# A change to a kernel

A Trainium2 kernel in raw Bass for eight cores. Each change is traced through the code before it is run; then its result is given, and at the end why.

## The inputs

From the reference program:

~~~python
D_MODEL = 1024
BATCH = 8
SEQ = 4096
DEPTH = 1
HEAD_DIM = 128
HEADS_PER_GROUP = 4
DILATED_GROUPS = ((128, 1), (512, 4), (2048, 16))
N_GROUPS = 3
N_ATTN_HEADS = N_GROUPS * HEADS_PER_GROUP
ATTN_WIDTH = N_ATTN_HEADS * HEAD_DIM
ATTN_OUT_WIDTH = HEADS_PER_GROUP * HEAD_DIM
BLOCK = 128
CONV_WIDTH = D_MODEL
CONV_K = 3
D_FF = 4 * D_MODEL
N_MOD = 6
IN_COLS = 3 * ATTN_WIDTH + 3 * CONV_WIDTH + 2 * D_MODEL
EPS = 1e-6
NEG_INF = -1e30
kernel_name = "hybrid_dilated_attn_shortconv_gated_block"
def setup_inputs(seed: int = 0) -> dict:
    key = jax.random.key(seed)
    ks = jax.random.split(key, 16)
    f32 = jnp.float32
    nrm = lambda k, shape, s: jax.random.normal(k, shape, f32) * s
    return {
        "x": jax.random.normal(ks[0], (BATCH, SEQ, D_MODEL), f32),
        "c": jax.random.normal(ks[1], (BATCH, D_MODEL), f32),
        "w_ada": nrm(ks[2], (DEPTH, D_MODEL, N_MOD * D_MODEL), D_MODEL ** -0.5),
        "b_ada": nrm(ks[3], (DEPTH, N_MOD * D_MODEL), 0.01),
        "g_norm_mix": 1.0 + nrm(ks[4], (DEPTH, D_MODEL), 0.02),
        "w_in": nrm(ks[5], (DEPTH, D_MODEL, IN_COLS), D_MODEL ** -0.5),
        "b_gate": nrm(ks[6], (DEPTH, 2 * D_MODEL), 0.01),
        "conv_w": nrm(ks[7], (DEPTH, CONV_K, CONV_WIDTH), CONV_K ** -0.5),
        "w_branch_attn": nrm(ks[8], (DEPTH, ATTN_OUT_WIDTH, D_MODEL), ATTN_OUT_WIDTH ** -0.5),
        "w_branch_conv": nrm(ks[9], (DEPTH, CONV_WIDTH, D_MODEL), CONV_WIDTH ** -0.5),
        "w_out": nrm(ks[10], (DEPTH, D_MODEL, D_MODEL), D_MODEL ** -0.5),
        "g_norm_mlp": 1.0 + nrm(ks[11], (DEPTH, D_MODEL), 0.02),
        "w_mlp_in": nrm(ks[12], (DEPTH, D_MODEL, D_FF), D_MODEL ** -0.5),
        "w_mlp_out": nrm(ks[13], (DEPTH, D_FF, D_MODEL), D_FF ** -0.5),
        "g_norm_final": 1.0 + nrm(ks[14], (D_MODEL,), 0.02),
    }
~~~

## The kernel

This version passes the check below. Parts that the changes do not touch are left out, as marked.

~~~python
import numpy as np
import concourse.bass as bass
import concourse.mybir as mybir
from concourse.alu_op_type import AluOpType as ALU
from concourse.bass_utils import run_bass_kernel_spmd
F32 = mybir.dt.float32
BF16 = mybir.dt.bfloat16
AF = mybir.ActivationFunctionType
D = 1024
S = 4096
NT = S // 128
KC = D // 128
DFF = 4096
IN_COLS = 9728
EPS = 1e-6
DIL = (1, 4, 16)
N_HEADS = 12
ENGS = ('pe', 'act', 'dve', 'pool', 'sp')
QSEMS = {'sp': 24, 'pool': 8, 'act': 8}
NEG = -30000.0
ROWB = 207 * 1024
CELL = 64
class Op:
    __slots__ = ('eng', 'fn', 'deps', 'is_dma', 'signal', 'rank', 'sem', 'cnt', 'prev', 'idx')
class Prog:
    def __init__(self):
        self.ops = {e: [] for e in ENGS}
        self.last = {}
        self.users = {}
        self.seen = {}
    def cells(self, a):
# ... lines 32 to 38 left out
        got = self.seen.get(key)
# ... lines 40 to 43 left out
        dims = [(s * es, n) for s, n in key[2][1:]]
# ... lines 45 to 53 left out
        got = tuple(sorted(out))
        self.seen[key] = got
        return got
    def add(self, eng, fn, reads=(), writes=(), rk=(), wk=(), is_dma=False, extra=()):
        op = Op()
        op.eng = eng
# ... lines 60 to 103 left out
    def emit(self, nc):
# ... lines 105 to 116 left out
        psem = {e: nc.alloc_semaphore('prog_' + e) for e in ('pe', 'act', 'dve', 'pool')}
        for q in ENGS:
# ... lines 119 to 121 left out
            sems = [nc.alloc_semaphore('dma_%s_%d' % (q, i)) for i in range(n_s)]
# ... lines 123 to 133 left out
        def emit_eng(e, E):
            known = {}
            def need(waits, d, pec):
                if d.is_dma:
                    key, val = d.sem, d.cnt
                else:
                    if d.eng == 'pe' and pec:
                        return
                    key, val = psem[d.eng], d.rank
                    assert val > 0
                k = id(key)
                if k not in waits or waits[k][1] < val:
                    waits[k] = (key, val)
            for op in prog.ops[e]:
                waits = {}
                pec = (e == 'pe' and not op.is_dma)
                for d in op.deps:
                    need(waits, d, pec)
                if op.is_dma and op.prev is not None:
                    need(waits, op.prev, False)
                for k, (sem, val) in waits.items():
                    if known.get(k, 0) >= val:
                        continue
                    E.wait_ge(sem, val)
                    known[k] = val
                if op.fn is None:
                    continue
                ins = op.fn(E)
                if op.is_dma:
                    ins.then_inc(op.sem, 16)
                elif op.signal:
                    ins.then_inc(psem[e], 1)
# ... lines 166 to 181 left out
class Builder:
    def __init__(self):
        nc = self.nc = bass.Bass('TRN2', target_bir_lowering=False)
        self.P = Prog()
        self.big = nc.alloc_sbuf_tensor('big', [128, ROWB // 4], F32)
        self.ps = [nc.alloc_psum_tensor('ps%d' % b, [128, 512], F32) for b in range(8)]
        self.stores = []
        self.bank = 0
    def din(self, name, shape, dt=F32):
        return self.nc.dram_tensor(name, list(shape), dt, kind='ExternalInput').ap()
    def dint(self, name, shape, dt):
        return self.nc.dram_tensor(name, list(shape), dt, kind='Internal').ap()
    def f32(self, kb, n, parts=128):
        o = int(kb * 1024)
        assert o % 64 == 0 and o + 4 * n <= ROWB, (kb, n)
        return self.big[0:parts, o // 4: o // 4 + n]
    def bf16(self, kb, n, parts=128):
        o = int(kb * 1024)
        assert o % 64 == 0 and o + 2 * n <= ROWB, (kb, n)
        return self.big[0:parts, o // 4: o // 4 + n // 2].bitcast(BF16)
    def psf(self, b):
        return self.ps[b][:, :]
    def psb(self, b):
        return self.ps[b][:, :].bitcast(BF16)
    def next_bank(self):
        b = self.bank % 8
        self.bank += 1
        return b
    def mm(self, out, lhsT, rhs, start, stop):
        return self.P.add('pe', lambda E: E.matmul(out, lhsT=lhsT, rhs=rhs, start=start, stop=stop),
                          reads=[lhsT, rhs], writes=[out])
    def tr(self, out, in_, identity):
        return self.P.add('pe', lambda E: E.transpose(out=out, in_=in_, identity=identity),
                          reads=[in_, identity], writes=[out])
    def act(self, out, in_, func, bias=None, scale=None, accum=None):
        kw = {}
        rd = [in_]
        wr = [out]
        if bias is not None:
            kw['bias'] = bias
            rd.append(bias)
        if scale is not None:
            kw['scale'] = scale
            if not isinstance(scale, float):
                rd.append(scale)
        if accum is not None:
            kw['accum_out'] = accum
            wr.append(accum)
        return self.P.add('act', lambda E: E.activation(out=out, in_=in_, func=func, **kw), reads=rd, writes=wr)
    def tt(self, eng, out, a, b, op):
        return self.P.add(eng, lambda E: E.tensor_tensor(out=out, in0=a, in1=b, op=op), reads=[a, b], writes=[out])
    def ts(self, eng, out, a, s1, s2, op0, op1=None):
        rd = [a] + [s for s in (s1, s2) if s is not None and not isinstance(s, float)]
        kw = {} if op1 is None else {'op1': op1}
        return self.P.add(eng, lambda E: E.tensor_scalar(out=out, in0=a, scalar1=s1, scalar2=s2, op0=op0, **kw),
                          reads=rd, writes=[out])
    def stt(self, eng, out, a, s, b, op0, op1):
        rd = [a, b] + ([] if isinstance(s, float) else [s])
        return self.P.add(eng, lambda E: E.scalar_tensor_tensor(out=out, in0=a, scalar=s, in1=b, op0=op0, op1=op1),
                          reads=rd, writes=[out])
    def cp(self, eng, out, a):
        return self.P.add(eng, lambda E: E.tensor_copy(out=out, in_=a), reads=[a], writes=[out])
    def memset(self, eng, out, v):
        return self.P.add(eng, lambda E: E.memset(out, v), writes=[out])
    def dma(self, q, out, in_, rk=(), wk=(), store=False, after=()):
        o = self.P.add(q, lambda E: E.dma_start(out=out, in_=in_), reads=[in_], writes=[out], rk=rk, wk=wk,
                       is_dma=True, extra=after)
        if store:
            self.stores.append(o)
        return o
    def load_cols(self, out, w, c0, n, after=()):
        return self.dma('pool', out, w[:, c0:c0 + n].rearrange('(k p) n -> p k n', p=128), after=after)
def front(B, io, C):
    P = B.P
    hT, idb, ones32, modc, onesc = C['hT'], C['idb'], C['ones32'], C['modc'], C['ones32'][:, 0:1]
    ring = [B.f32(68.5 + 8 * i, 2048) for i in range(3)]
    accm = B.f32(92.5, 2048)
    wv = [B.bf16(100.5 + 8 * i, 8 * 512).rearrange('p (k n) -> p k n', k=8) for i in range(3)]
    xt = [B.f32(k, D) for k in (124.5, 128.5, 140.5, 144.5, 156.5, 160.5)]
    xn = [B.bf16(172.5 + 2 * i, D) for i in range(4)]
    bb = B.f32(192.5, 512)
    junk = B.bf16(194.5, D)
    vst = [B.bf16(196.5 + i, 512) for i in range(6)]
    gst = B.f32(203.5, 512)
    id32 = B.f32(206, 128)
    n = {'x': 0, 'v': 0, 'st': 0, 'e': 0}
    def load_x(t):
        if t < 8:
            for i in range(4):
                r = t * 512 + i * 128
                B.dma('sp', xt[(t * 4 + i) % 6], io['x'][r:r + 128, :])
    B.dma('sp', C['c_sb'], io['ccol'])
    B.dma('sp', id32, io['ident'])
    load_x(0)
    def ada_load(p, k):
        B.dma('sp', ring[(p * 8 + k) % 3], io['w_ada'][k * 128:(k + 1) * 128, p * 2048:(p + 1) * 2048])
    def ada(p, k):
        w, c = ring[(p * 8 + k) % 3], C['cact'][:, k:k + 1]
        if k == 0:
            return B.ts('dve', accm, w, c, None, ALU.mult)
        return B.stt('dve', accm, w, c, accm, ALU.mult, ALU.add)
    for k in range(3):
        ada_load(0, k)
    B.dma('sp', C['bcol'], io['bcol'])
    B.dma('sp', C['gcol'], io['gcol'])
    B.dma('sp', C['bgate'], io['bgate'])
    B.dma('sp', C['convw'], io['convw'])
    B.cp('dve', idb, id32)
    B.memset('dve', C['onesb'], 1.0)
    B.memset('dve', ones32, 1.0)
    B.act(C['c_sig'], C['c_sb'], AF.Sigmoid)
    B.tt('dve', C['cact'], C['c_sb'], C['c_sig'], ALU.mult)
    def stats(t):
        st = C['stat'][t]
        tiles = [xt[(t * 4 + i) % 6] for i in range(4)]
        for i in range(4):
            B.act(junk, tiles[i], AF.Square, accum=st[:, i:i + 1])
        B.ts('dve', st[:, 0:4], st[:, 0:4], 1.0 / D, EPS, ALU.mult, ALU.add)
        B.act(st[:, 4:8], st[:, 0:4], AF.Sqrt)
        P.add('dve', lambda E: E.reciprocal(out=st[:, 8:12], in_=st[:, 4:8]), reads=[st[:, 4:8]],
              writes=[st[:, 8:12]])
        for i in range(4):
            B.ts('dve', xn[i], tiles[i], st[:, 8 + i:9 + i], None, ALU.mult)
    def flip(t, kp):
        b = B.next_bank()
        for kk in range(2):
            k = kp * 2 + kk
            for i in range(4):
                c0 = kk * 512 + i * 128
                B.tr(B.psb(b)[:, c0:c0 + 128], xn[i][:, k * 128:(k + 1) * 128], idb)
        if t == 0:
            B.act(hT[:, t, kp * 2:kp * 2 + 2, :], B.psb(b).rearrange('p (k t) -> p k t', k=2), AF.Copy)
            return
        for kk in range(2):
            k = kp * 2 + kk
            B.act(hT[:, t, k, :], B.psb(b)[:, kk * 512:(kk + 1) * 512], AF.Identity,
                  bias=modc[:, 8 + k:9 + k], scale=modc[:, k:k + 1])
    stats(0)
    for kp in range(4):
        flip(0, kp)
    for k in range(8):
        o = ada(0, k)
        if k + 3 < 8:
            ada_load(0, k + 3)
        if k == 1:
            B.load_cols(wv[0], io['w_in'], 3072, 512, after=[o])
        if k == 3:
            C['load_w'](0, after=[o])
    load_x(1)
    for p in (1, 2):
        B.load_cols(wv[p], io['w_in'], 3072 + p * 512, 512, after=[o])
    b = B.next_bank()
    pm = B.psf(b)
    for k in range(16):
        B.mm(pm[:, k:k + 1], accm[:, k * 128:(k + 1) * 128], onesc, True, True)
    B.tt('dve', modc[:, 8:16], pm[:, 0:8], C['bcol'][:, 0:8], ALU.add)
    B.tt('dve', modc[:, 0:8], pm[:, 8:16], C['bcol'][:, 8:16], ALU.add)
    B.stt('dve', modc[:, 0:8], modc[:, 0:8], 1.0, C['gcol'][:, 0:8], ALU.add, ALU.mult)
    for k in range(8):
        B.ts('dve', hT[:, 0, k, :], hT[:, 0, k, :], modc[:, k:k + 1], modc[:, 8 + k:9 + k], ALU.mult, ALU.add)
    def gate_rows(v, col0):
        for half in range(2):
            hs = slice(half * 512, (half + 1) * 512)
            b = B.next_bank()
            B.mm(B.psf(b), ones32, accm[:, col0 + half * 512:col0 + (half + 1) * 512], True, True)
            m0 = (2 if v == 0 else 5) * D + half * 512
            B.dma('sp', bb, io['b_ada'][0:1, m0:m0 + 512].partition_broadcast(128))
            B.tt('dve', gst, B.psf(b), bb, ALU.add)
            B.dma('sp', io['gbd'][v][:, hs], gst, wk=[('gbd', v, half)])
    def sums(col0):
        b = B.next_bank()
        for k in range(8):
            B.mm(B.psf(b)[:, k:k + 1], accm[:, col0 + k * 128:col0 + (k + 1) * 128], onesc, True, True)
        return B.psf(b)[:, 0:8]
    def end_pass(p):
        if p == 1:
            gate_rows(0, 0)
            B.tt('dve', modc[:, 24:32], sums(1024), C['bcol'][:, 24:32], ALU.add)
        else:
            B.tt('dve', modc[:, 16:24], sums(0), C['bcol'][:, 32:40], ALU.add)
            B.stt('dve', modc[:, 16:24], modc[:, 16:24], 1.0, C['gcol'][:, 8:16], ALU.add, ALU.mult)
            gate_rows(1, 1024)
    def value(t, g, i):
        b = B.next_bank()
        for k in range(8):
            B.mm(B.psf(b), hT[:, t, k, i * 128:(i + 1) * 128], wv[g][:, k, :], k == 0, k == 7)
        s = vst[n['v'] % 6]
        n['v'] += 1
        if n['v'] % 2:
            B.cp('dve', s, B.psf(b))
        else:
            B.act(s, B.psf(b), AF.Copy)
        r = t * 512 + i * 128
        B.dma('sp', io['vd'][g][r:r + 128, :], s, wk=[('vd', g, t, i)])
    late = [(p, k) for p in (1, 2) for k in range(8)]
    for p, k in late[:3]:
        ada_load(p, k)
    done = 0
    for t in range(8):
        groups = [(g, i) for g in range(3) for i in range(4)]
        for q, (g, i) in enumerate(groups):
            value(t, g, i)
            if q == 3 and t < 7:
                stats(t + 1)
                load_x(t + 2)
            if q == 4:
                C['load_v0'](t)
            if q in (5, 6) and t < 7:
                if done < 16 and not (t == 0 and q == 5):
                    p, k = late[done]
                    ada(p, k)
                    if done + 3 < 16:
                        ada_load(*late[done + 3])
                    done += 1
                    if k == 7:
                        end_pass(p)
            if q == 1 and 1 <= t and done < 16:
                p, k = late[done]
                ada(p, k)
                if done + 3 < 16:
                    ada_load(*late[done + 3])
                done += 1
                if k == 7:
                    end_pass(p)
            if q >= 8 and t < 7:
                flip(t + 1, q - 8)
        for u in C['qk'](0, t):
            u(B.next_bank)
        if t >= 2:
            B.dma('sp', io['hTd'][t], hT[:, t], wk=[('hTd', t)])
    assert done == 16, done
class Attention:
    def __init__(self, B, io, C):
        self.B, self.io, self.C = B, io, C
        self.acc = B.f32(100.5, 2 * S).rearrange('p (c t) -> p c t', c=2)
        self.q = [B.bf16(132.5, S), B.bf16(140.5, S)]
        self.k = [B.bf16(148.5, S), B.bf16(156.5, S)]
        self.v = [B.bf16(164.5 + 8 * i, S).rearrange('p (b e) -> p b e', b=32) for i in range(2)]
        self.w = [B.bf16(182.5 + 4 * i, 8 * 256).rearrange('p (k m n) -> p k m n', k=8, m=2) for i in range(2)]
        self.bias = [B.f32(190.5 + 2 * i, 512) for i in range(2)]
        self.sb = [B.f32(194.5 + 2 * i, 512) for i in range(3)]
        self.p = [B.bf16(200.5 + i, 512) for i in range(3)]
        self.heads = [(0, 0), (0, 2), (0, 1)] + [(j, g) for j in range(1, 4) for g in (2, 1, 0)]
        self.fill = 0
    def fill_bank(self):
        self.fill += 1
        return 5 + self.fill % 3
    def load_w(self, hi, after=()):
        j, g = self.heads[hi]
        for m in range(2):
            self.B.load_cols(self.w[hi % 2][:, :, m, :], self.io['w_in'], m * 1536 + (4 * g + j) * 128, 128, after)
    def load_bias(self, hi):
        j, g = self.heads[hi]
        self.B.dma('sp', self.bias[hi % 2], self.io['abias'][4 * g + j])
    def load_v0(self, t):
        src = self.io['vd'][0][t * 512:(t + 1) * 512, 0:128].rearrange('(n p) e -> p n e', p=128)
        self.B.dma('sp', self.v[0][:, 4 * t:4 * t + 4, :], src, rk=[('vd', 0, t, i) for i in range(4)])
    def load_v(self, hi):
        j, g = self.heads[hi]
        d = DIL[g]
        nb = 32 // d
        dst = self.v[hi % 2].rearrange('p (r n) e -> p r n e', r=d)
        src = self.io['vd'][g][:, j * 128:(j + 1) * 128].rearrange('(n p r) e -> p r n e', p=128, r=d)
        rk = [('vd', g, t, i) for t in range(8) for i in range(4)]
        if d == 4:
            for r in range(d):
                self.B.dma('sp', dst[:, r], src[:, r], rk=rk)
        else:
            for n in range(nb if d == 16 else 1):
                if d == 16:
                    self.B.dma('sp', dst[:, :, n, :], src[:, :, n, :], rk=rk)
                else:
                    self.B.dma('sp', dst[:, 0], src[:, 0], rk=rk)
    def qk(self, hi, t, kdve=False):
        B = self.B
        j, g = self.heads[hi]
        d = DIL[g]
        ws = hi % 2
        def unit(m):
            def u(bank):
                b = bank()
                for k in range(8):
                    B.mm(B.psf(b), self.w[ws][:, k, m, :], self.C['hT'][:, t, k, :], k == 0, k == 7)
                src = B.psf(b).rearrange('p (m r) -> p r m', r=d)
                dst = (self.q, self.k)[m][ws].rearrange('p (r l) -> p r l', r=d)
                dst = dst[:, :, t * (512 // d):(t + 1) * (512 // d)]
                if m == 0:
                    B.act(dst, src, AF.Copy, scale=float(128 ** -0.5))
                elif kdve:
                    B.cp('dve', dst, src)
                else:
                    B.act(dst, src, AF.Copy)
            return u
        return [unit(0), unit(1)]
    def order(self, g):
        if g == 1:
            return [r * 8 + 2 * m for m in range(4) for r in range(4)]
        return list(range(0, 32, 2))
    def scores(self, hi, pm):
        B = self.B
        j, g = self.heads[hi]
        nb = 32 // DIL[g]
        ws = hi % 2
        qb = self.order(g)[pm]
        s0 = 1 if qb % nb == 0 else 0
        s = (hi * 16 + pm) % 3
        sc = B.psf(s)
        q, k = ((lambda i, n=1, a=a: a[:, i * 128:(i + n) * 128]) for a in (self.q[ws], self.k[ws]))
        if s0 == 0:
            B.mm(sc[:, 0:128], k(qb - 1), q(qb), True, True)
        B.mm(sc[:, 128:384], k(qb), q(qb, 2), True, True)
        B.mm(sc[:, 384:512], k(qb + 1), q(qb + 1), True, True)
        v = slice(s0 * 128, 512)
        B.tt('dve', self.sb[s][:, v], sc[:, v], self.bias[ws][:, v], ALU.add)
        B.act(self.p[s][:, v], self.sb[s][:, v], AF.Exp)
    def pv(self, hi, pm):
        B = self.B
        j, g = self.heads[hi]
        d = DIL[g]
        nb = 32 // d
        v = self.v[hi % 2]
        qb = self.order(g)[pm]
        s0 = 1 if qb % nb == 0 else 0
        gp = hi * 16 + pm
        pb = B.psf(3 + gp % 2)
        p = self.p[gp % 3]
        p4 = p.rearrange('p (b t q) -> p b t q', b=2, t=2)
        ones = self.C['onesb']
        B.mm(pb[:, 0:256], v[:, qb, :], p[:, 128:384], True, False)
        if s0 == 0:
            B.mm(pb[:, 0:128], v[:, qb - 1, :], p[:, 0:128], False, False)
        B.mm(pb[:, 128:256], v[:, qb + 1, :], p[:, 384:512], False, True)
        if s0 == 0:
            B.mm(pb[:, 256:512], ones, p4[:, :, 0, :], True, False)
            B.mm(pb[:, 256:512], ones, p4[:, :, 1, :], False, True)
        else:
            B.mm(pb[:, 256:512], ones, p4[:, :, 1, :], True, False)
            B.mm(pb[:, 384:512], ones, p[:, 256:384], False, True)
        r, m = divmod(qb, nb)
        st = r + d * 128 * m
        av = self.acc[:, :, st: st + 255 * d + 1: d]
        pvv = pb.rearrange('p (c t) -> p c t', c=2)
        if hi % 3 == 0:
            B.act(av, pvv, AF.Copy)
        else:
            B.tt('dve', av, pvv, av, ALU.add)
    def finalize(self, j, p0, p1):
        B = self.B
        for p in range(p0, p1):
            sl = slice(p * 512, (p + 1) * 512)
            den = self.acc[:, 1, sl]
            B.act(den, den, AF.Ln)
            B.act(den, den, AF.Exp, scale=-1.0)
            B.tt('dve', self.C['oT'][:, j, sl], self.acc[:, 0, sl], den, ALU.mult)
    def run(self, last_fill):
        pre = self.C['precast']
        for hi in range(12):
            j, g = self.heads[hi]
            if hi == 0:
                self.load_w(1)
                self.load_bias(0)
            if hi + 1 < 12:
                self.load_bias(hi + 1)
                self.load_v(hi + 1)
                units = [u for t in range(8) for u in self.qk(hi + 1, t, hi % 3 == 0)]
            else:
                units = last_fill()
            if hi + 2 < 12:
                self.load_w(hi + 2)
            for _ in range(8):
                if pre:
                    pre.pop(0)()
            self.scores(hi, 0)
            self.scores(hi, 1)
            ui = 0
            for pm in range(16):
                if pm + 2 < 16:
                    self.scores(hi, pm + 2)
                tgt = ((pm + 1) * len(units) + 15) // 16
                while ui < tgt:
                    units[ui](self.fill_bank)
                    ui += 1
                self.pv(hi, pm)
                if hi % 3 == 2:
                    if g == 0 and pm % 2 == 1:
                        self.finalize(j, pm // 2, pm // 2 + 1)
                    if g == 1 and pm % 4 == 3:
                        self.finalize(j, pm // 4 * 2, pm // 4 * 2 + 2)
        assert not pre
class Tail:
    def __init__(self, B, io, C):
        self.B, self.io, self.C = B, io, C
        self.wc = [B.bf16(k, 8 * 384).rearrange('p (k m n) -> p k m n', k=8, m=3) for k in (180.5, 20.5, 26.5)]
        self.hc = [B.bf16(4.5 + 8 * i, 8 * 512).rearrange('p (k t) -> p k t', k=8) for i in range(2)]
        self.yT = B.bf16(40.5, 8 * 512).rearrange('p (k t) -> p k t', k=8)
        self.ccs = [B.f32(k, 512) for k in (48.5, 203.5)]
        self.ub = [B.f32(50.5 + 2 * i, 512) for i in range(2)]
        self.z = [B.f32(54.5 + 2.0625 * i, 514) for i in range(2)]
        g0 = (132.5, 148.5, 164.5)
        self.wg = [B.bf16(k, 28 * 128).rearrange('p (k n) -> p k n', k=28) for k in g0]
        self.wo = B.bf16(100.5, 8 * D).rearrange('p (k n) -> p k n', k=8)
        self.mrg = B.bf16(116.5, 8 * 512).rearrange('p (k t) -> p k t', k=8)
        self.h2s = B.bf16(124.5, 8 * 512).rearrange('p (k t) -> p k t', k=8)
        self.xt = [B.f32(k, D) for k in (139.5, 143.5, 155.5, 159.5)]
        self.xn = [B.bf16(171.5 + 2 * i, D) for i in range(4)]
        self.sa = [B.f32(32.5 + 2 * i, 512) for i in range(2)]
        self.sb = [B.f32(186.5 + 2 * i, 512) for i in range(2)]
        self.tm = [B.f32(36.5 + 2 * i, 512) for i in range(2)]
        self.g1b = B.f32(190.5, D)
        self.junk = B.bf16(196.5, D)
        at = (58.625, 20.5, 48.5, 4.5, 12.5, 40.5, 28.5, 180.5)
        self.w1 = [B.bf16(k, 8 * 512).rearrange('p (k n) -> p k n', k=8) for k in at]
        at = (100.5, 108.5, 116.5, 124.5, 132.5, 140.5, 148.5, 156.5)
        self.w2 = [B.bf16(k, 4 * D).rearrange('p (a n) -> p a n', a=4) for k in at]
        self.fT = B.bf16(68.5, 32 * 512).rearrange('p (j t) -> p j t', j=32)
        self.h2 = [B.bf16(k, 8 * 512).rearrange('p (k t) -> p k t', k=8) for k in (199.0, 164.5)]
        self.xo = [B.f32(172.5 + 4 * i, D) for i in range(2)]
        self.gfb = B.f32(36.5, D)
        self.g2b = B.f32(190.5, D)
        self.rl = [B.f32(k, 512) for k in (56.5, 188.5)]
        self.n = {'conv': 0, 'gate': 0, 'tm': 0, 'st': 0, 'rl': 0, 'cl': 0, 'gl': 0}
        self.carry = C['carry']
    def load_conv(self):
# ... lines 605 to 607 left out
        self.n['cl'] += 1
        self.B.dma('sp', self.wc[i % 3], self.io['wcb'][i % 8], rk=[('wcb', i % 8, m) for m in range(3)])
    def load_gate(self):
        i = self.n['gl']
        if i >= 64:
            return
        self.n['gl'] += 1
        self.B.dma('sp', self.wg[i % 3], self.io['wgb'][i % 8], rk=[('wgb', i % 8, m) for m in range(4)])
    def load_h(self, t):
        if 2 <= t < 8:
            self.B.dma('sp', self.hc[t % 2], self.io['hTd'][t], rk=[('hTd', t)])
    def load_x(self, t):
        for i in range(4):
            r = t * 512 + i * 128
            self.B.dma('sp', self.xt[i], self.io['x'][r:r + 128, :])
    def load_w1(self, j):
        self.B.dma('sp', self.w1[j], self.io['w1b'][:, j * 512:(j + 1) * 512].rearrange('(k p) n -> p k n', p=128),
                   rk=[('w1b', k) for k in range(8)])
    def load_w2(self, j):
        self.B.dma('sp', self.w2[j], self.io['w2b'][j * 512:(j + 1) * 512, :].rearrange('(a p) n -> p a n', p=128),
                   rk=[('w2b', j)])
    def conv_units(self, t):
        B, C = self.B, self.C
        units = []
        for c in range(8):
            def first(bank, c=c):
                s = self.n['conv'] % 2
                w = self.wc[self.n['conv'] % 3]
                b = bank()
                for k in range(8):
                    B.mm(B.psf(b), w[:, k, 1, :], self.hc[t % 2][:, k, :], k == 0, k == 7)
                B.act(self.ccs[s], B.psf(b), AF.Copy)
            def second(bank, c=c):
                s = self.n['conv'] % 2
                w = self.wc[self.n['conv'] % 3]
# ... lines 643 to 652 left out
                if t < 7:
                    B.cp('pool', cr, z[:, 512:514])
            def third(bank, c=c):
                s = self.n['conv'] % 2
                w = self.wc[self.n['conv'] % 3]
# ... lines 658 to 668 left out
    def gate(self, t, f):
        B, C = self.B, self.C
        w = self.wg[self.n['gate'] % 3]
        s = self.n['gate'] % 2
        self.n['gate'] += 1
        h = self.hc[t % 2]
        ts = slice(t * 512, (t + 1) * 512)
        for k0, bias, dst in ((12, C['bgate'][:, f:f + 1], self.sa[s]), (20, C['bgate'][:, 8 + f:9 + f], self.sb[s])):
            b = B.next_bank()
            for k in range(8):
                B.mm(B.psf(b), w[:, k0 + k, :], h[:, k, :], k == 0, k == 7)
            B.act(dst, B.psf(b), AF.Sigmoid, bias=bias)
        b = B.next_bank()
        for k in range(4):
            B.mm(B.psf(b), w[:, k, :], C['oT'][:, k, ts], k == 0, k == 3)
        B.tt('dve', self.tm[s], B.psf(b), self.sa[s], ALU.mult)
        b = B.next_bank()
        for k in range(8):
            B.mm(B.psf(b), w[:, 4 + k, :], self.yT[:, k, :], k == 0, k == 7)
        B.tt('dve', self.sb[s], B.psf(b), self.sb[s], ALU.mult)
        B.tt('pool', self.mrg[:, f, :], self.tm[s], self.sb[s], ALU.add)
        self.load_gate()
    def square(self, src, col):
        self.B.act(self.junk, src, AF.Square, accum=col)
    def rstd(self, st, n):
        B = self.B
# ... lines 695 to 700 left out
        st = self.C['stat'][self.n['st'] % 32]
        self.n['st'] += 1
        return st
    def out(self, t, i):
        B = self.B
        x = self.xt[i]
        for half in range(2):
            hs = slice(half * 512, (half + 1) * 512)
            b = B.next_bank()
            for f in range(8):
                B.mm(B.psf(b), self.mrg[:, f, i * 128:(i + 1) * 128], self.wo[:, f, hs], f == 0, f == 7)
            tm = self.tm[self.n['tm'] % 2]
            self.n['tm'] += 1
            B.tt('dve', tm, B.psf(b), self.g1b[:, hs], ALU.mult)
            B.tt('dve', x[:, hs], tm, x[:, hs], ALU.add)
        r = t * 512 + i * 128
        B.dma('sp', self.io['x1s'][r:r + 128, :], x, wk=[('x1s', t, i)])
        if i == 0:
            self.sums = self.next_stat()
        self.square(x, self.sums[:, i:i + 1])
        if i == 3:
            rs = self.rstd(self.sums, 4)
            for n in range(4):
                B.ts('dve', self.xn[n], self.xt[n], rs[:, n:n + 1], None, ALU.mult)
    def flip(self, t):
        B, C = self.B, self.C
        for kp in range(4):
            b = B.next_bank()
            for kk in range(2):
                k = kp * 2 + kk
                for i in range(4):
                    c0 = kk * 512 + i * 128
                    B.tr(B.psb(b)[:, c0:c0 + 128], self.xn[i][:, k * 128:(k + 1) * 128], C['idb'])
            for kk in range(2):
                k = kp * 2 + kk
                B.act(self.h2s[:, k, :], B.psb(b)[:, kk * 512:(kk + 1) * 512], AF.Identity,
                      bias=C['modc'][:, 24 + k:25 + k], scale=C['modc'][:, 16 + k:17 + k])
        B.dma('sp', self.io['h2d'][t], self.h2s, wk=[('h2d', t)])
    def load_h2(self, t):
        if t < 8:
            self.B.dma('sp', self.h2[t % 2], self.io['h2d'][t], rk=[('h2d', t)])
    def mlp_in(self, t, j):
        B = self.B
# ... lines 744 to 755 left out
    def mlp_out(self, t, i):
        B = self.B
        q = t * 4 + i
        x = self.xo[q % 2]
        for half in range(2):
# ... lines 761 to 768 left out
        st = self.next_stat()
        self.square(x, st[:, 0:1])
        rs = self.rstd(st, 1)
        B.stt('dve', x, x, rs, self.gfb, ALU.mult, ALU.mult)
        B.dma('sp', self.io['out'][q * 128:(q + 1) * 128, :], x, store=True)
        self.load_xo(q + 2)
    def before(self):
# ... lines 776 to 781 left out
        return self.conv_units(0)
    def run(self):
        B, io = self.B, self.io
        B.dma('sp', self.g1b, io['gbd'][0], rk=[('gbd', 0, 0), ('gbd', 0, 1)])
        for k in range(8):
            B.dma('pool', self.wo[:, k, :], io['w_out'][k * 128:(k + 1) * 128, :])
        self.load_w1(0)
        for f in range(8):
            self.gate(0, f)
        for t in range(1, 8):
            self.load_x(t - 1)
            for u in self.conv_units(t):
                u(B.next_bank)
            if t == 7:
                self.load_h2(0)
                for j in (3, 1, 2):
                    self.load_w1(j)
            for i in range(4):
                self.out(t - 1, i)
            if t < 7:
                self.load_h(t + 1)
            for f in range(8):
                self.gate(t, f)
                if f == 1:
                    self.flip(t - 1)
        self.load_x(7)
        for j in (4, 5, 6, 7):
            self.load_w1(j)
        for j in range(4):
            self.mlp_in(0, j)
        for i in range(4):
            self.out(7, i)
        for j in range(4, 8):
            self.mlp_in(0, j)
        self.flip(7)
        for j in range(8):
            self.load_w2(j)
        B.dma('sp', self.g2b, io['gbd'][1], rk=[('gbd', 1, 0), ('gbd', 1, 1)])
        B.dma('sp', self.gfb, io['gvec'][0:1, 2 * D:3 * D].partition_broadcast(128))
        self.load_xo(0)
        self.load_xo(1)
        for j in range(8, 32):
            self.mlp_in(0, j)
        for t in range(8):
            self.load_h2(t + 1)
            if t:
                for j in range(32):
                    self.mlp_in(t, j)
            for i in range(4):
                self.mlp_out(t, i)
def build_program():
    B = Builder()
    io = {}
    for name, shape in (('x', [S, D]), ('ccol', [128, 8]), ('w_ada', [D, 6 * D]), ('b_ada', [1, 6 * D]),
                        ('gvec', [1, 3 * D]), ('bcol', [128, 48]), ('gcol', [128, 24]), ('w_in', [D, IN_COLS]), ('bgate', [128, 16]), ('convw', [128, 24]),
                        ('w_ba', [512, D]), ('w_bc', [D, D]), ('w_out', [D, D]), ('w1', [D, DFF]),
                        ('w2', [DFF, D]), ('abias', [N_HEADS, 128, 512]), ('ident', [128, 128])):
        io[name] = B.din(name, shape)
    io['out'] = B.nc.dram_tensor('out', [S, D], F32, kind='ExternalOutput').ap()
    for name, shape, dt in (('x1s', [S, D], F32), ('gbd', [2, 128, D], F32), ('w1b', [D, DFF], BF16),
                            ('w2b', [DFF, D], BF16), ('vd', [3, S, 512], BF16), ('hTd', [8, 128, 8, 512], BF16),
                            ('h2d', [8, 128, 8, 512], BF16), ('wcb', [8, 128, 8, 3, 128], BF16),
                            ('wgb', [8, 128, 28, 128], BF16)):
        io[name] = B.dint(name, shape, dt)
    C = {}
    C['idb'] = B.bf16(0, 128)
    C['onesb'] = B.bf16(0.25, 128)
    C['ones32'] = B.f32(0.5, 128)
    C['modc'] = B.f32(1, 32)
    C['bgate'] = B.f32(1.125, 16)
    C['convw'] = B.f32(1.1875, 24)
    C['c_sb'] = B.f32(1.3125, 8)
    C['c_sig'] = B.f32(1.375, 8)
    C['cact'] = B.f32(1.4375, 8)
    C['carry'] = [B.f32(1.5 + i / 16, 2) for i in range(8)]
    C['stat'] = [B.f32(2 + i / 16, 16) for i in range(32)]
    C['hT'] = B.bf16(4.5, KC * S).rearrange('p (c k t) -> p c k t', c=8, k=KC)
    C['bcol'] = B.f32(4, 48)
    C['gcol'] = B.f32(4.1875, 24)
    C['oT'] = B.bf16(68.5, 4 * S).rearrange('p (j t) -> p j t', j=4)
    pre = []
    def cast(out, in_, wk):
        pre.append(lambda: B.dma('pool', out, in_, wk=wk))
    def cols(w, c0, n=128):
        return w[:, c0:c0 + n].rearrange('(k p) n -> p k n', p=128)
    for c in range(8):
        for m in range(3):
            cast(io['wcb'][c][:, :, m, :], cols(io['w_in'], 4608 + m * 1024 + c * 128), [('wcb', c, m)])
    for f in range(8):
        cast(io['wgb'][f][:, 0:4, :], cols(io['w_ba'], f * 128), [('wgb', f, 0)])
        cast(io['wgb'][f][:, 4:12, :], cols(io['w_bc'], f * 128), [('wgb', f, 1)])
        for m in range(2):
            cast(io['wgb'][f][:, 12 + 8 * m:20 + 8 * m, :], cols(io['w_in'], 7680 + m * 1024 + f * 128),
                 [('wgb', f, 2 + m)])
    for k in range(8):
        cast(io['w1b'][k * 128:(k + 1) * 128, :], io['w1'][k * 128:(k + 1) * 128, :], [('w1b', k)])
    for k in range(8):
        cast(io['w2b'][k * 512:(k + 1) * 512, :].rearrange('(a p) n -> p a n', p=128),
             io['w2'][k * 512:(k + 1) * 512, :].rearrange('(a p) n -> p a n', p=128), [('w2b', k)])
    C['precast'] = pre
    att = Attention(B, io, C)
    C['load_w'], C['load_v0'], C['qk'] = att.load_w, att.load_v0, att.qk
    front(B, io, C)
    tail = Tail(B, io, C)
    att.run(tail.before)
    tail.run()
    B.P.add('sp', None, extra=B.stores)
    B.P.emit(B.nc)
    return B.nc
def _alibi_bias_table():
    slopes = 2.0 ** (-8.0 * np.arange(1, N_HEADS + 1, dtype=np.float64) / N_HEADS)
    kj = np.arange(128)[:, None]
    qi = np.arange(128)[None, :]
    tab = np.zeros((N_HEADS, 128, 4, 128), np.float32)
    for h in range(N_HEADS):
        d = DIL[h // 4]
        c = slopes[h] * d
        dprev = 128 + qi - kj
# ... lines 900 to 936 left out
_CACHE = {}
# ... lines 938 to 946 left out
~~~

## The check

Each version is built for the chip and then run in the instruction-level simulator with its race detector on. The run must end, and the outputs must be finite and agree with the reference within bounds. A version can fail by a data race, a semaphore race, a deadlock, NaN or inf, wrong values, a read of memory that it has not written, or a refusal by the build. The simulator fills memory that was never written with NaN and refuses most reads of bytes that still belong to an earlier tile.

## Change 1, to the kernel above

~~~diff
--- before.py
+++ after.py
@@ -259,12 +259,11 @@
     wv = [B.bf16(100.5 + 8 * i, 8 * 512).rearrange('p (k n) -> p k n', k=8) for i in range(3)]
     xt = [B.f32(k, D) for k in (124.5, 128.5, 140.5, 144.5, 156.5, 160.5)]
     xn = [B.bf16(172.5 + 2 * i, D) for i in range(4)]
-    bb = B.f32(192.5, 512)
-    junk = B.bf16(194.5, D)
-    vst = [B.bf16(196.5 + i, 512) for i in range(6)]
-    gst = B.f32(203.5, 512)
-    id32 = B.f32(206, 128)
-    n = {'x': 0, 'v': 0, 'st': 0, 'e': 0}
+    bb = [B.f32(190.5 + 2 * i, 512) for i in range(2)]
+    junk = B.bf16(180.5, D)
+    vst = [B.bf16(194.5 + 4 * i, 2048).rearrange('p (j i e) -> p j i e', j=4, i=4) for i in range(3)]
+    id32 = B.f32(206.5, 128)
+    n = {'v': 0, 'g': 0}
     def load_x(t):
         if t < 8:
             for i in range(4):
@@ -280,8 +279,18 @@
         if k == 0:
             return B.ts('dve', accm, w, c, None, ALU.mult)
         return B.stt('dve', accm, w, c, accm, ALU.mult, ALU.add)
-    for k in range(3):
-        ada_load(0, k)
+    def ada_half(h, k):
+        w = ring[k % 3][:, h * 1024:(h + 1) * 1024]
+        B.dma('sp', w, io['w_ada'][k * 128:(k + 1) * 128, h * 1024:(h + 1) * 1024])
+    def sum_half(h, k):
+        hs = slice(h * 1024, (h + 1) * 1024)
+        w, c = ring[k % 3][:, hs], C['cact'][:, k:k + 1]
+        if k == 0:
+            return B.ts('dve', accm[:, hs], w, c, None, ALU.mult)
+        return B.stt('dve', accm[:, hs], w, c, accm[:, hs], ALU.mult, ALU.add)
+    pieces = [(h, k) for h in range(2) for k in range(8)]
+    for h, k in pieces[:3]:
+        ada_half(h, k)
     B.dma('sp', C['bcol'], io['bcol'])
     B.dma('sp', C['gcol'], io['gcol'])
     B.dma('sp', C['bgate'], io['bgate'])
@@ -319,97 +328,136 @@
     stats(0)
     for kp in range(4):
         flip(0, kp)
-    for k in range(8):
-        o = ada(0, k)
-        if k + 3 < 8:
-            ada_load(0, k + 3)
-        if k == 1:
+    b = B.next_bank()
+    pm = B.psf(b)
+    for q, (h, k) in enumerate(pieces):
+        o = sum_half(h, k)
+        if q + 3 < 16:
+            ada_half(*pieces[q + 3])
+        if q == 3:
             B.load_cols(wv[0], io['w_in'], 3072, 512, after=[o])
-        if k == 3:
+        if q == 7:
             C['load_w'](0, after=[o])
+        if k == 7:
+            for c in range(8):
+                B.mm(pm[:, h * 8 + c:h * 8 + c + 1], accm[:, (h * 8 + c) * 128:(h * 8 + c + 1) * 128], onesc,
+                     True, True)
+            if h == 0:
+                B.tt('dve', modc[:, 8:16], pm[:, 0:8], C['bcol'][:, 0:8], ALU.add)
     load_x(1)
     for p in (1, 2):
         B.load_cols(wv[p], io['w_in'], 3072 + p * 512, 512, after=[o])
-    b = B.next_bank()
-    pm = B.psf(b)
-    for k in range(16):
-        B.mm(pm[:, k:k + 1], accm[:, k * 128:(k + 1) * 128], onesc, True, True)
-    B.tt('dve', modc[:, 8:16], pm[:, 0:8], C['bcol'][:, 0:8], ALU.add)
     B.tt('dve', modc[:, 0:8], pm[:, 8:16], C['bcol'][:, 8:16], ALU.add)
     B.stt('dve', modc[:, 0:8], modc[:, 0:8], 1.0, C['gcol'][:, 0:8], ALU.add, ALU.mult)
     for k in range(8):
         B.ts('dve', hT[:, 0, k, :], hT[:, 0, k, :], modc[:, k:k + 1], modc[:, 8 + k:9 + k], ALU.mult, ALU.add)
-    def gate_rows(v, col0):
+    def gate_load(v):
+        for half in range(2):
+            m0 = (2 if v == 0 else 5) * D + half * 512
+            B.dma('sp', bb[half], io['b_ada'][0:1, m0:m0 + 512].partition_broadcast(128))
+    def gate_rows(v, col0, bank):
         for half in range(2):
             hs = slice(half * 512, (half + 1) * 512)
-            b = B.next_bank()
+            b = bank()
             B.mm(B.psf(b), ones32, accm[:, col0 + half * 512:col0 + (half + 1) * 512], True, True)
-            m0 = (2 if v == 0 else 5) * D + half * 512
-            B.dma('sp', bb, io['b_ada'][0:1, m0:m0 + 512].partition_broadcast(128))
-            B.tt('dve', gst, B.psf(b), bb, ALU.add)
-            B.dma('sp', io['gbd'][v][:, hs], gst, wk=[('gbd', v, half)])
-    def sums(col0):
-        b = B.next_bank()
+            B.tt('dve', bb[half], B.psf(b), bb[half], ALU.add)
+            B.dma('sp', io['gbd'][v][:, hs], bb[half], wk=[('gbd', v, half)])
+    def sums(col0, bank):
+        b = bank()
         for k in range(8):
             B.mm(B.psf(b)[:, k:k + 1], accm[:, col0 + k * 128:col0 + (k + 1) * 128], onesc, True, True)
         return B.psf(b)[:, 0:8]
-    def end_pass(p):
+    def end_pass(p, bank):
         if p == 1:
-            gate_rows(0, 0)
-            B.tt('dve', modc[:, 24:32], sums(1024), C['bcol'][:, 24:32], ALU.add)
+            gate_rows(0, 0, bank)
+            B.tt('dve', modc[:, 24:32], sums(1024, bank), C['bcol'][:, 24:32], ALU.add)
         else:
-            B.tt('dve', modc[:, 16:24], sums(0), C['bcol'][:, 32:40], ALU.add)
+            B.tt('dve', modc[:, 16:24], sums(0, bank), C['bcol'][:, 32:40], ALU.add)
             B.stt('dve', modc[:, 16:24], modc[:, 16:24], 1.0, C['gcol'][:, 8:16], ALU.add, ALU.mult)
-            gate_rows(1, 1024)
+            gate_rows(1, 1024, bank)
+    def late_piece(q):
+        p, k = 1 + q // 8, q % 8
+        def piece(bank):
+            if k == 0:
+                gate_load(p - 1)
+            ada(p, k)
+            if q + 3 < 16:
+                ada_load(1 + (q + 3) // 8, (q + 3) % 8)
+            if k == 7:
+                end_pass(p, bank)
+                if p == 2:
+                    C['load_bias'](1)
+        return piece
+    late = C['late']
+    late += [late_piece(q) for q in range(16)]
     def value(t, g, i):
         b = B.next_bank()
+        h = hT[:, t]
+        if g == 2:
+            h = h.rearrange('p k (q a b) -> p k b a q', a=4, b=4)
         for k in range(8):
-            B.mm(B.psf(b), hT[:, t, k, i * 128:(i + 1) * 128], wv[g][:, k, :], k == 0, k == 7)
-        s = vst[n['v'] % 6]
+            if g == 0:
+                l = h[:, k, i * 128:(i + 1) * 128]
+            elif g == 1:
+                l = h[:, k, i:512:4]
+            else:
+                l = h[:, k, i]
+            B.mm(B.psf(b), l, wv[g][:, k, :], k == 0, k == 7)
+        s = vst[n['g'] % 3]
+        src = B.psf(b).rearrange('p (j e) -> p j e', j=4)
         n['v'] += 1
         if n['v'] % 2:
-            B.cp('dve', s, B.psf(b))
+            B.cp('dve', s[:, :, i, :], src)
         else:
-            B.act(s, B.psf(b), AF.Copy)
-        r = t * 512 + i * 128
-        B.dma('sp', io['vd'][g][r:r + 128, :], s, wk=[('vd', g, t, i)])
-    late = [(p, k) for p in (1, 2) for k in range(8)]
-    for p, k in late[:3]:
-        ada_load(p, k)
-    done = 0
+            B.act(s[:, :, i, :], src, AF.Copy)
+        if i < 3:
+            return
+        n['g'] += 1
+        if g < 2:
+            dst = io['vd'][4 * g:4 * g + 4, :, 4 * t:4 * t + 4, :].rearrange('j p i e -> p j (i e)')
+            B.dma('sp', dst, s.rearrange('p j i e -> p j (i e)'), wk=[('vd', g, t)])
+            return
+        for a in range(4):
+            c = t // 4 * 16 + a * 4
+            dst = io['vd'][8:12, t % 4 * 32:t % 4 * 32 + 32, c:c + 4, :].rearrange('j p i e -> p j (i e)')
+            B.dma('sp', dst, s[a * 32:a * 32 + 32].rearrange('p j i e -> p j (i e)'), wk=[('vd', 2, t, a)])
+    work = []
     for t in range(8):
-        groups = [(g, i) for g in range(3) for i in range(4)]
-        for q, (g, i) in enumerate(groups):
-            value(t, g, i)
-            if q == 3 and t < 7:
+        v = [[(t, g, i) for i in range(4)] for g in range(3)]
+        work.append((t, 'v', v[0]))
+        work.append((t, 'q', None))
+        work.append((t, 'v', v[1]))
+        work.append((t, 'v', v[2]))
+    work = work[0:3] + work[4:6] + work[3:4] + work[6:]
+    ready = 0
+    for t, kind, items in work:
+        if kind == 'q':
+            us = C['qk'](0, t)
+            for u in us:
+                u(B.next_bank)
+            if t >= 2:
+                B.dma('sp', io['hTd'][t], hT[:, t], wk=[('hTd', t)])
+            if t == 0:
+                stats(1)
+                load_x(2)
+                for kp in range(4):
+                    flip(1, kp)
+                for q in range(3):
+                    ada_load(1, q)
+            continue
+        for i, it in enumerate(items):
+            value(*it)
+            g = it[1]
+            if t >= 1 and g == 1 and i == 0 and t < 7:
                 stats(t + 1)
                 load_x(t + 2)
-            if q == 4:
-                C['load_v0'](t)
-            if q in (5, 6) and t < 7:
-                if done < 16 and not (t == 0 and q == 5):
-                    p, k = late[done]
-                    ada(p, k)
-                    if done + 3 < 16:
-                        ada_load(*late[done + 3])
-                    done += 1
-                    if k == 7:
-                        end_pass(p)
-            if q == 1 and 1 <= t and done < 16:
-                p, k = late[done]
-                ada(p, k)
-                if done + 3 < 16:
-                    ada_load(*late[done + 3])
-                done += 1
-                if k == 7:
-                    end_pass(p)
-            if q >= 8 and t < 7:
-                flip(t + 1, q - 8)
-        for u in C['qk'](0, t):
-            u(B.next_bank)
-        if t >= 2:
-            B.dma('sp', io['hTd'][t], hT[:, t], wk=[('hTd', t)])
-    assert done == 16, done
+            if t >= 1 and g == 2 and t < 7:
+                flip(t + 1, i)
+            if t >= 1 and g == 0 and i == 1:
+                late.pop(0)(B.next_bank)
+        if items[0][1] == 0:
+            C['load_v0'](t)
+    C['load_bias'](0)
 class Attention:
     def __init__(self, B, io, C):
         self.B, self.io, self.C = B, io, C
@@ -434,24 +482,11 @@
         j, g = self.heads[hi]
         self.B.dma('sp', self.bias[hi % 2], self.io['abias'][4 * g + j])
     def load_v0(self, t):
-        src = self.io['vd'][0][t * 512:(t + 1) * 512, 0:128].rearrange('(n p) e -> p n e', p=128)
-        self.B.dma('sp', self.v[0][:, 4 * t:4 * t + 4, :], src, rk=[('vd', 0, t, i) for i in range(4)])
+        self.B.dma('sp', self.v[0][:, 4 * t:4 * t + 4, :], self.io['vd'][0][:, 4 * t:4 * t + 4, :], rk=[('vd', 0, t)])
     def load_v(self, hi):
         j, g = self.heads[hi]
-        d = DIL[g]
-        nb = 32 // d
-        dst = self.v[hi % 2].rearrange('p (r n) e -> p r n e', r=d)
-        src = self.io['vd'][g][:, j * 128:(j + 1) * 128].rearrange('(n p r) e -> p r n e', p=128, r=d)
-        rk = [('vd', g, t, i) for t in range(8) for i in range(4)]
-        if d == 4:
-            for r in range(d):
-                self.B.dma('sp', dst[:, r], src[:, r], rk=rk)
-        else:
-            for n in range(nb if d == 16 else 1):
-                if d == 16:
-                    self.B.dma('sp', dst[:, :, n, :], src[:, :, n, :], rk=rk)
-                else:
-                    self.B.dma('sp', dst[:, 0], src[:, 0], rk=rk)
+        rk = [('vd', g, t) for t in range(8)] if g < 2 else [('vd', 2, t, a) for t in range(8) for a in range(4)]
+        self.B.dma('sp', self.v[hi % 2], self.io['vd'][4 * g + j], rk=rk)
     def qk(self, hi, t, kdve=False):
         B = self.B
         j, g = self.heads[hi]
@@ -499,7 +534,7 @@
         j, g = self.heads[hi]
         d = DIL[g]
         nb = 32 // d
-        v = self.v[hi % 2]
+        v = (lambda q: self.v[hi % 2][:, q % nb * d + q // nb, :])
         qb = self.order(g)[pm]
         s0 = 1 if qb % nb == 0 else 0
         gp = hi * 16 + pm
@@ -507,10 +542,10 @@
         p = self.p[gp % 3]
         p4 = p.rearrange('p (b t q) -> p b t q', b=2, t=2)
         ones = self.C['onesb']
-        B.mm(pb[:, 0:256], v[:, qb, :], p[:, 128:384], True, False)
+        B.mm(pb[:, 0:256], v(qb), p[:, 128:384], True, False)
         if s0 == 0:
-            B.mm(pb[:, 0:128], v[:, qb - 1, :], p[:, 0:128], False, False)
-        B.mm(pb[:, 128:256], v[:, qb + 1, :], p[:, 384:512], False, True)
+            B.mm(pb[:, 0:128], v(qb - 1), p[:, 0:128], False, False)
+        B.mm(pb[:, 128:256], v(qb + 1), p[:, 384:512], False, True)
         if s0 == 0:
             B.mm(pb[:, 256:512], ones, p4[:, :, 0, :], True, False)
             B.mm(pb[:, 256:512], ones, p4[:, :, 1, :], False, True)
@@ -534,21 +569,21 @@
             B.act(den, den, AF.Exp, scale=-1.0)
             B.tt('dve', self.C['oT'][:, j, sl], self.acc[:, 0, sl], den, ALU.mult)
     def run(self, last_fill):
-        pre = self.C['precast']
+        pre, late = self.C['precast'], self.C['late']
         for hi in range(12):
             j, g = self.heads[hi]
             if hi == 0:
                 self.load_w(1)
-                self.load_bias(0)
             if hi + 1 < 12:
-                self.load_bias(hi + 1)
+                if hi:
+                    self.load_bias(hi + 1)
                 self.load_v(hi + 1)
                 units = [u for t in range(8) for u in self.qk(hi + 1, t, hi % 3 == 0)]
             else:
                 units = last_fill()
             if hi + 2 < 12:
                 self.load_w(hi + 2)
-            for _ in range(8):
+            for _ in range(6):
                 if pre:
                     pre.pop(0)()
             self.scores(hi, 0)
@@ -562,12 +597,14 @@
                     units[ui](self.fill_bank)
                     ui += 1
                 self.pv(hi, pm)
+                if late and pm % 2 == 1 and pm < 15:
+                    late.pop(0)(self.fill_bank)
                 if hi % 3 == 2:
                     if g == 0 and pm % 2 == 1:
                         self.finalize(j, pm // 2, pm // 2 + 1)
                     if g == 1 and pm % 4 == 3:
                         self.finalize(j, pm // 4 * 2, pm // 4 * 2 + 2)
-        assert not pre
+        assert not pre and not late
 class Tail:
     def __init__(self, B, io, C):
         self.B, self.io, self.C = B, io, C
@@ -620,6 +657,17 @@
         for i in range(4):
             r = t * 512 + i * 128
             self.B.dma('sp', self.xt[i], self.io['x'][r:r + 128, :])
+    def cast_mlp(self, n):
+        B, io = self.B, self.io
+        for k in (n, n + 1):
+            if k < 8:
+                r = slice(k * 128, (k + 1) * 128)
+                B.dma('pool', io['w1b'][r, :], io['w1'][r, :], wk=[('w1b', k)])
+            k -= 4
+            if 0 <= k < 8:
+                r = slice(k * 512, (k + 1) * 512)
+                B.dma('pool', io['w2b'][r, :].rearrange('(a p) n -> p a n', p=128),
+                      io['w2'][r, :].rearrange('(a p) n -> p a n', p=128), wk=[('w2b', k)])
     def load_w1(self, j):
         self.B.dma('sp', self.w1[j], self.io['w1b'][:, j * 512:(j + 1) * 512].rearrange('(k p) n -> p k n', p=128),
                    rk=[('w1b', k) for k in range(8)])
@@ -785,7 +833,6 @@
         B.dma('sp', self.g1b, io['gbd'][0], rk=[('gbd', 0, 0), ('gbd', 0, 1)])
         for k in range(8):
             B.dma('pool', self.wo[:, k, :], io['w_out'][k * 128:(k + 1) * 128, :])
-        self.load_w1(0)
         for f in range(8):
             self.gate(0, f)
         for t in range(1, 8):
@@ -794,8 +841,9 @@
                 u(B.next_bank)
             if t == 7:
                 self.load_h2(0)
-                for j in (3, 1, 2):
+                for j in (0, 3, 1, 2):
                     self.load_w1(j)
+            self.cast_mlp(2 * (t - 1))
             for i in range(4):
                 self.out(t - 1, i)
             if t < 7:
@@ -839,7 +887,7 @@
         io[name] = B.din(name, shape)
     io['out'] = B.nc.dram_tensor('out', [S, D], F32, kind='ExternalOutput').ap()
     for name, shape, dt in (('x1s', [S, D], F32), ('gbd', [2, 128, D], F32), ('w1b', [D, DFF], BF16),
-                            ('w2b', [DFF, D], BF16), ('vd', [3, S, 512], BF16), ('hTd', [8, 128, 8, 512], BF16),
+                            ('w2b', [DFF, D], BF16), ('vd', [12, 128, 32, 128], BF16), ('hTd', [8, 128, 8, 512], BF16),
                             ('h2d', [8, 128, 8, 512], BF16), ('wcb', [8, 128, 8, 3, 128], BF16),
                             ('wgb', [8, 128, 28, 128], BF16)):
         io[name] = B.dint(name, shape, dt)
@@ -873,14 +921,10 @@
         for m in range(2):
             cast(io['wgb'][f][:, 12 + 8 * m:20 + 8 * m, :], cols(io['w_in'], 7680 + m * 1024 + f * 128),
                  [('wgb', f, 2 + m)])
-    for k in range(8):
-        cast(io['w1b'][k * 128:(k + 1) * 128, :], io['w1'][k * 128:(k + 1) * 128, :], [('w1b', k)])
-    for k in range(8):
-        cast(io['w2b'][k * 512:(k + 1) * 512, :].rearrange('(a p) n -> p a n', p=128),
-             io['w2'][k * 512:(k + 1) * 512, :].rearrange('(a p) n -> p a n', p=128), [('w2b', k)])
     C['precast'] = pre
     att = Attention(B, io, C)
-    C['load_w'], C['load_v0'], C['qk'] = att.load_w, att.load_v0, att.qk
+    C['load_w'], C['load_v0'], C['qk'], C['load_bias'] = att.load_w, att.load_v0, att.qk, att.load_bias
+    C['late'] = []
     front(B, io, C)
     tail = Tail(B, io, C)
     att.run(tail.before)
~~~

### Trace

1. The hunks, in order.
- Front buffers: `bb` becomes two f32 tiles at 190.5 and 192.5 KB. `junk` moves to 180.5, `vst` becomes three 4 KB tiles from 194.5, `gst` goes, `id32` moves to 206.5.
- Ada pass 0 becomes halves (`ada_half`, `sum_half`), sharing PSUM bank `pm`.
- `gate_rows`, `sums`, `end_pass` take a bank function. `late_piece` makes 16 closures in `C['late']`.
- `value` takes strided stationary operands and stores four tiles at once into a new `vd` of shape [12,128,32,128].
- A new work order for t, with `load_bias(0)` at the end of `front`.
- `load_v0`, `load_v` and `pv` use the new layout.
- `run` pops late pieces, defers `load_bias(1)` and pops 6 casts per head.
- Tail: `cast_mlp` takes the w1b and w2b casts, and `load_w1(0)` moves to t == 7.

2. Space. `id32` starts at 206.5*1024 = 211456 and ends at 211968 = 207*1024, exactly `ROWB`. 211456/64 = 3304, so the assert holds. `vst` covers 194.5 to 206.5. `junk` covers 180.5 to 182.5, between `xn` (ending 180.5) and `w[0]` (starting 182.5). `w[1]` ends at 190.5. Within `front` nothing overlaps.

3. Ada halves. Piece q uses `ring[k % 3]` in half h. Pieces 0, 1, 2 are preloaded and q+3 is loaded after q. Piece 7 is (0,7), slot 1. Piece 8 is (1,0), slot 0 at the upper half, loaded at q = 5. Piece 10 is (1,2), slot 2, loaded at q = 7. Each slot half sees k = 0..7 in order. Nothing is read unloaded.

4. Bank `pm`: can the h = 1 matmuls write while VectorE reads `pm[:, 0:8]`? Columns 0:8 are bytes 0..31 and 8:16 are bytes 32..63 of one bank, and `cells` keys a PSUM tensor by its name alone, so the tracker sees a conflict whatever the columns. The matmuls use start=True on separate columns and accumulate nothing, so clearing the bank's bits does no harm; the Trainium skill's PSUM page says `first_mm` clears bits, not data.

5. Value layout, g = 2. `'p k (q a b) -> p k b a q'` with a = b = 4 gives q = 32. `h[:, k, i]` is [128,4,32] with steps 4 and 16, so output partition a*32+q holds token t*512+16q+4a+i. Its residue is 4a+i and its position t*32+q, hence block t//4 and partition (t%4)*32+q. The store writes partitions `t % 4 * 32` on, columns `t // 4 * 16 + a * 4` + i. `pv` reads `q % nb * d + q // nb` = n*16+r, which matches. For g = 1, token 4m+i has residue i and block t, column 4t+i, against n*4+r. For g = 0 the column is 4t+i. All three agree.

6. Keys. Stores sign ('vd', g, t) for g < 2 and ('vd', 2, t, a) for g = 2; `load_v` names the same keys, and `load_v0(t)` names ('vd', 0, t) after its store. The four g = 2 stores cover all 128 partitions over t%4 and all 32 columns over t//4 and a, so each byte of `vd` is written before its read.

7. Work order. After reordering: t0 v0, t0 q, t0 v1, t1 v0, t1 q, t0 v2, t1 v1, t1 v2, and so on. t0 q runs `stats(1)` and four `flip(1, kp)`, so `hT[:, 1]` exists before t1 v0. `stats(t+1)` at t >= 1, g = 1 and the flips at g = 2 precede the next t. These orders hold.

8. Late pieces in `front`. The pop is `if t >= 1 and g == 0 and i == 1`. Group 0 occurs once per t, so t = 1..7 pops seven pieces, q = 0..6. All are p = 1. At q = 0, k == 0 runs `gate_load(0)`, filling `bb[0]` and `bb[1]` with the b_ada row for gate 0. The reader is `end_pass(1, bank)` at q = 7, which `front` does not reach. The three `ada_load(1, q)` preloads come before the first pop, so the ring is sound.

9. Late pieces in `run`. The pop is at `pm % 2 == 1 and pm < 15`: pm = 1,3,5,7,9,11,13, seven in head 0. So q = 7 runs at hi = 0, pm = 1; q = 8 at pm = 3; q = 13 at pm = 13. Then q = 14 and 15 run at hi = 1, pm = 1 and 3. The assert `not late` holds. `ring` and `accm` at 68.5..100.5 are shared with `oT`, first written by `finalize` at hi = 2, after q = 15. No clash there.

10. `bb` against the bias tables: what lies at 190.5..194.5 during attention? `self.bias = [B.f32(190.5 + 2 * i, 512) ...]` has exactly the bytes of `bb[0]` and `bb[1]`. `front` ends with `C['load_bias'](0)`, overwriting `bb[0]` after `gate_load(0)` and before q = 7. At hi = 0, pm = 1, `B.tt('dve', bb[half], B.psf(b), bb[half], ALU.add)` therefore adds head 0's bias table, not b_ada, for half 0. The result goes to `gbd[0]`, columns 0..511, later `g1b`. Program-order tracking makes this deterministic, since the read follows the DMA.

11. The reverse direction. The same instruction replaces `bias[0]` by table plus gate values while head 0 still has scores: pm = 0..3 have been issued by then, and pm 4..15 remain. At pm = 3, q = 8 runs `gate_load(1)`, which puts b_ada values of order 0.01 over `bias[0]`. The scores from pm index 6 on add these in place of ALiBi and mask, so keys that should be masked enter the sums.

12. Head 1. `load_bias(1)` is called only in q = 15, at hi = 1, pm = 3, while `scores(1, 0)` to `scores(1, 5)` read `bias[1]`, still `bb[1]` with b_ada values. Also `load_bias(2)` at the start of hi = 1 overwrites `bb[0]` before q = 15 runs `gate_rows(1, 1024, bank)`, so `gbd[1]` half 0 contains head 2's table, and head 2 then sees table plus gate.

13. Finite or not? Every byte read there has been written. `NEG = -30000.0` suggests large table entries, though `_alibi_bias_table` is partly left out. Even 30000 times an order-one branch output, squared and summed over 1024, stays far inside fp32. Unmasked scores give moderate exponentials, and the denominators are positive. No NaN or inf follows.

14. Remaining places. Casts: 24 + 32 = 56 entries against 72 pops, so `not pre` holds. `cast_mlp(2*(t-1))` covers w1b k = 0..7 by t = 4 and w2b 0..7 by t = 6; the w1 loads come at t == 7 and the w2 loads later, so keys exist first. `fill_bank` gives banks 5..7, apart from scores 0..2 and pv 3..4. `add`, `cells` and `emit` are partly left out; nothing printed shows a lost order.

15. Weighing. Steps 10 to 12 are certain on every schedule: the shared bytes at 190.5..194.5 corrupt both gate rows and the bias of the first three heads. No race, unwritten read, cycle or refused operand was found ahead of them. The forecast is a run that ends with finite but wrong output.

Verdict before the run: it gives wrong values (chance of passing: 4 in 100).

### Result

The version was refused by the build.

~~~text
AssertionError: matmul: the stationary operand (lhsT) lowers to [[105984, 128], [4, 4], [16, 32]], which must be a [K, M] pattern with exactly one free dimension (got 3 dims including the partition dim); slice or rearrange lhsT so its free dims merge (the compiler back end: "RHS AP can only have one free dimension")
  line 167, in emit: @block.tensor
  line 169, in _: emit_eng('pe', E)
  line 161, in emit_eng: ins = op.fn(E)
  line 211, in <lambda>: return self.P.add('pe', lambda E: E.matmul(out, lhsT=lhsT, rhs=rhs, start=start, stop=stop),
~~~

## Trying a fix

The message refuses a stationary operand of three dims, `[105984, 128], [4, 4], [16, 32]`: the partition dim, then 4 steps of 4 and 32 steps of 16. Step 5 recounts this exact shape for `h[:, k, i]` with g = 2, but checks only its values and never the one-free-dimension rule. The change's `'p k (q a b) -> p k b a q'` set it off. A repair needs one free stride and the same V values. `i:512:4` places token 16q+4a+i on partition 4q+a. Keeping group 2 of `vd` packed by t, as 128 rows of 512, makes each q own 2048 adjacent elements, which the load takes back as one partition's 16 blocks. No partition-strided access is needed. The refusal stopped the run before steps 10 to 12 could show. `bb` therefore moves to 180.5 and 203.5, is loaded only at k == 7, and `load_bias(1)` returns to head 0.

~~~diff
--- before.py
+++ after.py
@@ -260,5 +260,5 @@
     xt = [B.f32(k, D) for k in (124.5, 128.5, 140.5, 144.5, 156.5, 160.5)]
     xn = [B.bf16(172.5 + 2 * i, D) for i in range(4)]
-    bb = [B.f32(190.5 + 2 * i, 512) for i in range(2)]
+    bb = [B.f32(kb, 512) for kb in (180.5, 203.5)]
     junk = B.bf16(180.5, D)
     vst = [B.bf16(194.5 + 4 * i, 2048).rearrange('p (j i e) -> p j i e', j=4, i=4) for i in range(3)]
@@ -379,13 +379,10 @@
         p, k = 1 + q // 8, q % 8
         def piece(bank):
-            if k == 0:
-                gate_load(p - 1)
             ada(p, k)
             if q + 3 < 16:
                 ada_load(1 + (q + 3) // 8, (q + 3) % 8)
             if k == 7:
+                gate_load(p - 1)
                 end_pass(p, bank)
-                if p == 2:
-                    C['load_bias'](1)
         return piece
     late = C['late']
@@ -394,13 +391,9 @@
         b = B.next_bank()
         h = hT[:, t]
-        if g == 2:
-            h = h.rearrange('p k (q a b) -> p k b a q', a=4, b=4)
         for k in range(8):
             if g == 0:
                 l = h[:, k, i * 128:(i + 1) * 128]
-            elif g == 1:
+            else:
                 l = h[:, k, i:512:4]
-            else:
-                l = h[:, k, i]
             B.mm(B.psf(b), l, wv[g][:, k, :], k == 0, k == 7)
         s = vst[n['g'] % 3]
@@ -418,8 +411,6 @@
             B.dma('sp', dst, s.rearrange('p j i e -> p j (i e)'), wk=[('vd', g, t)])
             return
-        for a in range(4):
-            c = t // 4 * 16 + a * 4
-            dst = io['vd'][8:12, t % 4 * 32:t % 4 * 32 + 32, c:c + 4, :].rearrange('j p i e -> p j (i e)')
-            B.dma('sp', dst, s[a * 32:a * 32 + 32].rearrange('p j i e -> p j (i e)'), wk=[('vd', 2, t, a)])
+        dst = io['vd'][8:12, 16 * t:16 * t + 16, :, :].rearrange('j r (s i) e -> (r s) j (i e)', i=4)
+        B.dma('sp', dst, s.rearrange('p j i e -> p j (i e)'), wk=[('vd', 2, t)])
     work = []
     for t in range(8):
@@ -486,6 +477,11 @@
     def load_v(self, hi):
         j, g = self.heads[hi]
-        rk = [('vd', g, t) for t in range(8)] if g < 2 else [('vd', 2, t, a) for t in range(8) for a in range(4)]
-        self.B.dma('sp', self.v[hi % 2], self.io['vd'][4 * g + j], rk=rk)
+        rk = [('vd', g, t) for t in range(8)]
+        if g < 2:
+            self.B.dma('sp', self.v[hi % 2], self.io['vd'][4 * g + j], rk=rk)
+            return
+        for u in range(2):
+            src = self.io['vd'][8 + j, 64 * u:64 * u + 64, :, :].rearrange('r (s i) e -> (r s) i e', s=2)
+            self.B.dma('sp', self.v[hi % 2][:, 16 * u:16 * u + 16, :], src, rk=rk)
     def qk(self, hi, t, kdve=False):
         B = self.B
@@ -576,6 +572,5 @@
                 self.load_w(1)
             if hi + 1 < 12:
-                if hi:
-                    self.load_bias(hi + 1)
+                self.load_bias(hi + 1)
                 self.load_v(hi + 1)
                 units = [u for t in range(8) for u in self.qk(hi + 1, t, hi % 3 == 0)]
~~~

Every value matmul then has one free dimension, and the packed store and the two-half load give block 16u+4a+i on partition (t%4)*32+q, as `pv` expects. Junk and `vst` have had their last use when `gate_load` first runs, and the tail takes 180.5 and 203.5 only after head 1. The main risks are that `rearrange` may refuse to split and merge at once, and that a left-out line may hide another fault. A pass is more likely than not. Chance of passing: 80 in 100.

The patched version passed the check.

The pass confirms that the packed `vd` layout builds and gives right values; the patched version was not run on a chip. It cures the refused operand. The move of `bb` and the return of `load_bias(1)` were in the same run, so no run tested them alone. It gives up loading `b_ada` seven pieces ahead, since `gate_load` now stands directly before `end_pass`. No other printed lhsT has two free dimensions.

## Why change 1 failed

The deciding rule comes from the message: lhsT must be a [K, M] pattern with exactly one free dimension. Two neighbouring free dimensions that each count more than one, like the 4 and 32 here, merge only when the outer step equals the inner step times its count. Before the change, `value` passed the contiguous slice `hT[:, t, k, i * 128:(i + 1) * 128]` for all three groups, so nothing had to merge.

For the second fault, tracked order between two uses of the same bytes does not keep the first content alive for a later reader.

On a chip. The build refuses this version, so no program exists and nothing reaches a chip.

The trace in hindsight. Step 5 used the two steps and counts only for the token layout, which is correct, and never asked whether lhsT accepts two free dimensions. Step 15 then reported no "refused operand" without any step having tested the shape, and its forecast of a run that ends is false, since the build refuses the version. The shape was visible in the `rearrange` of the change.

Step 2 is false in "Within `front` nothing overlaps": `C['load_bias'](0)` runs in `front` and writes the bytes of `bb[0]`. Step 3 is false in "Each slot half sees k = 0..7 in order": a slot is `ring[k % 3]`, so each slot half sees only every third k, such as 0, 3, 6 for slot 0. Its conclusion that nothing is read unloaded holds. Step 4 speaks for the tracker, whose `cells` is only partly printed.

The second fault, found in steps 10 to 12, stands by the printed addresses and order. No run shows it, because the refusal comes first and the patched version mends both at once. Its pass shows only that the separated buffers and the earlier `load_bias(1)` give right values.

To carry over. When a change feeds a rearranged view to a matmul's lhsT, write out its step and count pairs and check that the free dimensions merge into one (outer step equal to inner step times inner count), besides checking which token each row holds.
